# A change to a kernel

A Trainium2 kernel in raw Bass. Each change is traced through the code before it is run; then its result is given, and at the end why.

## The inputs

From the reference program:

~~~python
D_MODEL = 1024
BATCH = 1
SEQ = 512
DEPTH = 2
GRID_W = 64
NA_HEADS = 8
NA_HEAD_DIM = 64
NA_WIN_ROWS = 8
NA_WIN_COLS = 16
NA_W = NA_HEADS * NA_HEAD_DIM
RET_HEADS = 4
RET_QK_DIM = 128
RET_V_DIM = 256
RET_CHUNK = 128
RET_QK_W = RET_HEADS * RET_QK_DIM
RET_V_W = RET_HEADS * RET_V_DIM
ROPE_BASE = 10000.0
IN_SIZES = (NA_W, NA_W, NA_W, RET_QK_W, RET_QK_W, RET_V_W, RET_V_W, D_MODEL, D_MODEL)
IN_SPLITS = tuple(int(s) for s in np.cumsum(IN_SIZES)[:-1])
D_IN = int(sum(IN_SIZES))
D_FF = 2816
CONV_W = 3
PLE_DIM = 256
LN_EPS = 1e-5
GN_EPS = 1e-6
DEEPNORM_ALPHA = (2.0 * DEPTH) ** 0.25
DEEPNORM_BETA = (8.0 * DEPTH) ** -0.25
DEPTH_2 = 1
D_MIX = D_MODEL
D_POOL = D_MIX // 2
D_SSM = D_MIX - D_POOL
POOL_WINDOWS = (2, 4, 8, 16)
N_POOL_GROUPS = len(POOL_WINDOWS)
POOL_GROUP = D_POOL // N_POOL_GROUPS
SSM_GROUP = 16
N_SSM_GROUPS = D_SSM // SSM_GROUP
SSM_STATE = 64
D_FF_2 = -(-8 * D_MODEL // (3 * 256)) * 256
RMS_EPS = 1e-6
DT_MIN = 1e-3
DT_MAX = 1e-1
def setup_inputs(seed=0):
    out = dict(first_inputs(seed))
    for name, value in second_inputs(seed + 1).items():
        if name != "x":
            out[name + "_2"] = value
    return out
def setup_inputs(seed=0):
    import zlib
    import numpy as np
    out = dict(_drawn_inputs(seed))
    spreads = {}
    factors = {'na_rpb': 48.0,
     'ret_decay_b': 21.408,
     'w_branch_a': 5.518,
     'conv_b': 8.0,
     'norm_mix_2': 6.115,
     'pool_scale_2': 6.814,
     'lam_re_2': 64.0,
     'lam_im_2': 42.6,
     'log_dt_2': 43.52,
     'b_re_2': 60.344,
     'b_im_2': 60.392,
     'c_re_2': 59.288,
     'c_im_2': 59.08,
     'b_glu_2': 200.0,
     'norm_ffn_2': 16.581,
     'norm_final_2': 22.443,
     'ret_decay_f': 23.848,
     'ln1_b': 8.0,
     'ln2_b': 8.0}
    for name, (base, spread) in spreads.items():
        noise = np.random.default_rng([zlib.crc32(name.encode()), seed]).standard_normal(out[name].shape)
        drawn = base * np.exp(spread * noise) if base else spread * noise
        out[name] = __import__('jax').numpy.asarray(drawn.astype(out[name].dtype))
    for name, factor in factors.items():
        out[name] = (out[name] * factor).astype(out[name].dtype)
    return out
~~~

## The kernel

This version passes the check below. Parts that the changes do not touch are left out, as marked.

~~~python
import concourse.bass as bass
from concourse import mybir
from contextlib import ExitStack
F32 = mybir.dt.float32
F32R = mybir.dt.float32r
ALU = mybir.AluOpType
ACT = mybir.ActivationFunctionType
P = 128
T = 512
D = 1024
KT = D // P
DEPTH = 2
GRID_W, ROWS, WIN_ROWS, WIN_COLS = 64, 8, 8, 16
# ... lines 14 to 16 left out
KEYS = 4 * HC * ROWS
RET_H, RET_DK, RET_DV = 4, 128, 256
FF = 2816
FT = FF // P
PLE_T = 2
ALPHA = (2.0 * DEPTH) ** 0.25
# ... lines 23 to 28 stand in the diff
OUT0 = BR0 + BR_U
PLE0 = OUT0 + OUT_U
UP0 = PLE0 + PLE_U
DOWN0 = UP0 + UP_U
# ... lines 33 to 60 left out
NORM_C, POOLS_C, SKIP_C, BGLU_C, HALF_C, QUART_C, INV_C = 0, 24, 28, 32, 36, 38, 42
# ... lines 62 to 73 left out
OUT_ORDER, OUT_EARLY = (0, 1, 6, 7, 2, 3, 4, 5), 6
# ... lines 75 to 80 left out
def build(nc, a, out):
    ctx = ExitStack()
    with ctx:
        at = [nc.sbuf_base]
        def place(name, shape, dt=F32, offset=None):
            size = 4
            for s in shape[1:]:
                size *= s
            if offset is None:
                offset, at[0] = at[0], at[0] + (size + 31) // 32 * 32
            return nc.alloc_sbuf_tensor_at(name, shape, dt, offset=offset)
# ... lines 92 to 100 stand in the diff
        z = place("z", [P, KT, T])
        ident = place("ident", [P, P])
        mean_w = place("mean_w", [P, P])
        pick = place("pick", [P, 4, P])
# ... lines 105 to 109 left out
        decay = place("decay", [P, 2, DEPTH * RET_H])
        decay_a = place("decay_a", [P, 2 * DEPTH * RET_H])
        decay_b = place("decay_b", [P, 2 * DEPTH * RET_H])
        at[0] = (at[0] + 127) // 128 * 128
        c_at = at[0]
        rope = place("rope", [P, 2, T])
        delta = place("delta", [P, 7 * P])
        masks = place("masks", [P, 3, KEYS])
# ... lines 118 to 120 left out
        a_at = at[0]
# ... lines 122 to 137 left out
        bias = place("bias", [P, 2, KEYS], offset=z_at + 8192)
        bias_raw = place("bias_raw", [P, 2, 3 * P], offset=z_at + 12288)
        masks_raw = [place(f"masks_raw{i}", [P, 3, 3 * P], offset=o) for i, o in enumerate((a_at + 24576, z_at - KT * T * 4))]
# ... lines 141 to 144 left out
        r_lo = [place(f"r_{n}_lo", [P, T], F32R, offset=tmp_at + 6144 + 2048 * i) for i, n in enumerate("qk")]
        r_tmp = place("r_tmp", [P, T], offset=tmp_at + 10240)
        na_lo = [place(f"na_{n}_lo", [P, T], F32R, offset=tmp_at + 12288 + 2048 * i) for i, n in enumerate("qk")]
        r_v = place("r_v", [P, 4, RET_DV], F32R, offset=tmp_at + 12288)
        r_hi = [place(f"r_{n}_hi", [P, T], F32R, offset=tmp_at + 16384 + 2048 * i) for i, n in enumerate("qk")]
        sg = place("sg", [P, 2, T], offset=tmp_at + 16384)
        pt = place("pt", [P, 8, KEYS], offset=tmp_at + 20480)
        o_n = place("o_n", [P, 4, RET_DV], offset=tmp_at + 23552)
# ... lines 153 to 158 stand in the diff
        sq = [place(f"sq{i}", [P, T], offset=a_at + 8192 + 2048 * i) for i in range(4)]
        sq_out = [place(f"sq_out{i}", [P, T], offset=tmp_at + 2048 * i) for i in range(KT)]
        rstd = place("rstd", [P, T], offset=a_at + 16384)
        p_sig = [place(f"p_sig{i}", [P, T], offset=a_at + 18432 + 2048 * i) for i in range(4)]
        g_hi = place("g_hi", [P, FT, T], F32R, offset=a_at)
        g_lo = place("g_lo", [P, FT, T], F32R, offset=a_at + FT * T * 4)
        at[0] = max(at[0], a_at + 2 * FT * T * 4)
        z_sum_at = at[0]
# ... lines 167 to 232 left out
        U_BANK, S_BANK, T_BANK, Y_BANK, O_BANK = bank[0:2], bank[2:4], bank[4:6], bank[6], bank[7]
# ... lines 234 to 238 left out
        LN_SQ, LN_SHIFT = U_BANK[0][:, 0:P], S_BANK[1][:, 0:P]
        landed = [sem(f"unit_landed{i}") for i in range(RING)]
        hi_done = sem("unit_hi_done")
        lo_done = sem("unit_lo_done")
        unit_used = sem("unit_used")
# ... lines 244 to 250 stand in the diff
        delta_in, masks_in, cos_sin_in = sem("delta_in"), sem("masks_in"), sem("cos_sin_in")
        pe_params_in, decay_in = sem("ident_and_pick_in"), sem("decay_in")
        bias_in, bias_set, masks_set = sem("bias_in"), sem("bias_in_key_order"), sem("masks_in_key_order")
        na_hi, rope_hi, rope_lo, rv_hi = sem("na_qk_hi"), sem("rope_hi"), sem("rope_lo"), sem("ret_v_hi")
        pr_hi_s, pr_lo_s = sem("ret_scores_hi"), sem("ret_scores_lo")
        vt_done, v_ready = sem("v_turned"), sem("v_ready")
        dterm_copy, dtab_moved = sem("decay_rates_copied"), sem("decay_table_moved")
        dterm, dtab_ready = sem("decay_terms"), sem("decay_table_ready")
# ... lines 259 to 308 left out
        def stand(eng, passed):
            eng.sem_inc(passed, 1)
# ... lines 311 to 315 left out
        def in_key_order(copy, dst, src, done):
            for n, (block, half) in enumerate(((0, 1), (1, 0), (1, 1), (2, 0))):
                part = src[:, :, block * P:(block + 1) * P].rearrange("p m (r h c) -> p m r h c", r=ROWS, h=2)[:, :, :, half, :]
                copy(dst[:, :, 64 * n:64 * n + 64].rearrange("p m (r c) -> p m r c", r=ROWS), part).then_inc(done, 1)
# ... lines 320 to 332 left out
        def free_before(L, r, i=0):
            return L * (LAYER_R // 2) + i + r // 2 + 1
        def after_result(L, r, i=0):
            return bank_free[r % 2], free_before(L, r, i) + 1
        @block.sync
        def _(sp):
# ... lines 339 to 359 stand in the diff
                sp.dma_start(dst[:], a[src]).then_inc(params_in, 16)
            def load_halves(s, u, half):
                src = a["w"][u:u + 2][:, :, half * 4 * P:(half + 1) * 4 * P].rearrange("s p n -> p s n")
                sp.dma_start(stage[s][:, :, :].rearrange("p (s k) n -> p s (k n)", s=2), src).then_inc(landed[s], 16)
            mix_u = DEPTH * LAYER_U
            with sp.Fori(1, (mix_u + GLU_U0) // RING) as n:
                for s in range(RING):
                    sp.wait_ge(lo_done, n * RING + (s - RING + 1))
                    load(s, n * RING + s)
            for u in range(GLU_U0, GU_U0 + 2):
                s = u % RING
                sp.wait_ge(lo_done, mix_u + u - RING + 1)
# ... lines 372 to 379 left out
            with sp.Fori((mix_u + GU_U0 + 2) // RING, N_UNITS // RING) as n:
                for s in range(RING):
                    sp.wait_ge(lo_done, n * RING + (s - RING + 1))
                    load(s, n * RING + s)
            for first, end in ((0, 2), (2, 4), (4, 6), (6, 7), (7, 8)):
                sp.wait_ge(normed, MIX * 2 * KT + end)
                sp.dma_start(out[:, first:end, :], out_t[:, first:end, :]).then_inc(out_done, 16)
            sp.wait_ge(out_done, 16 * 5)
        @block.gpsimd
        def _(pool):
            def low_part(n, s):
                pool.wait_ge(hi_done, n * RING + (s + 1))
                pool.tensor_tensor(w_lo[s][:, :, :], stage[s][:, :, :], w_hi[s][:, :, :].bitcast(F32),
                                   ALU.subtract).then_inc(lo_done, 1)
# ... lines 394 to 409 left out
            def exp_rest(x, k, bits, pause):
# ... lines 411 to 414 left out
                ts(k, k, ROUND, None, ALU.subtract).then_inc(*step())
# ... lines 416 to 704 left out
        def _(pe):
# ... lines 706 to 709 left out
            def take_unit(L, u, i=0):
                pe.wait_ge(lo_done, L * LAYER_U + i + u + 1)
            def take_bank(L, r, i=0):
                pe.wait_ge(bank_free[r % 2], free_before(L, r, i))
                return U_BANK[r % 2]
            def wt(u, k):
                s = u % RING
                return w_hi[s][:, k, :], w_lo[s][:, k, :]
            def feature_unit(L, u, r, rhs, ui=0, ri=0, inside=lambda k: None):
# ... lines 719 to 723 left out
                mm.then_inc(unit_used, 1)
            def x_parts(k):
                return xh[:, k, :], xl[:, k, :]
# ... lines 727 to 729 left out
            def high_pass(dst, w, x, start):
                return pe.matmul(dst, w, x[0], start=start, stop=False)
            def low_pass(dst, w, x, stop):
                return pe.matmul(dst, w[0], x[1], start=False, stop=stop)
            def first_units(L, u, r, x_done, ui=0, ri=0, parts=x_parts, inside=lambda k: None, steps=range(2, KT + 2)):
                dst = [U_BANK[(r + i) % 2][:, :] for i in range(2)]
                for k in range(KT + 4):
                    inside(k)
                    second = [c for c in range(KT) if steps[c] == k]
                    for i, low, c in ((0, False, k), (0, True, k - 1), (1, False, second[0] if second else -1), (1, True, k - 4)):
                        if not 0 <= c < KT:
                            continue
                        if low:
                            if i == 0:
                                pe.wait_ge(x_lo, x_done + (c + 1))
                            mm = low_pass(dst[i], wt(u + i, c), parts(c), c == KT - 1)
                            if c == KT - 1:
                                mm.then_inc(unit_used, 1)
                        else:
                            if c == 0:
                                pe.wait_ge(hi_done, L * LAYER_U + ui + (u + i + 1))
                                take_bank(L, r + i, ri)
                            if i == 0:
                                pe.wait_ge(x_hi, x_done + (c + 1))
                            high_pass(dst[i], wt(u + i, c)[0], parts(c), c == 0)
# ... lines 755 to 760 stand in the diff
                    if half == 0 and b % 2 == 0:
                        take_bank(L, r + b // 2, ri)
                    dst = U_BANK[(r + b // 2) % 2][:, b % 2 * RET_DV:(b % 2 + 1) * RET_DV]
                    for k in range(4):
                        s = (u + half) % RING
                        w_pair = [x[s][:, 2 * k:2 * k + 2, :].rearrange("p f n -> p (f n)") for x in (w_hi, w_lo)]
                        c = 4 * half + k
# ... lines 768 to 774 stand in the diff
                    for r in range(2):
                        pe.wait_ge(*after_result(L, r, ri))
                        pe.wait_ge(s_free[r], it * 6 + 1)
                        pe.wait_ge(ot_read, it * 2 + (r + 1))
                    for j in range(CB):
                        keys = slice(first_key(j), first_key(j) + KEYS)
                        for n, (a_, b_) in enumerate(((0, 0), (0, 1), (1, 0))):
# ... lines 782 to 788 left out
                def turn_v():
                    pe.wait_ge(*after_result(L, 2, ri))
# ... lines 791 to 807 left out
                def pv():
# ... lines 809 to 811 left out
                    for j in range(CB):
                        for m, (cols, slot) in enumerate(key_chunks(j)):
                            for hh in range(2):
                                r0 = hh * NA_DH
# ... lines 816 to 822 stand in the diff
                feature_unit(L, 3, 3, x_parts, ui, ri)
                feature_unit(L, 4, 4, x_parts, ui, ri)
                turn_probs(0)
                turn_probs(1)
                token_units(L, 5, 5, 0, ui, ri)
                turn_probs(2)
                turn_probs(3)
                token_units(L, 5, 5, 1, ui, ri)
# ... lines 831 to 838 left out
                for r in (5, 6):
                    pe.wait_ge(*after_result(L, r, ri))
# ... lines 841 to 856 left out
            def branches(L, i):
                ui, ri = i * 8, i * 5
# ... lines 859 to 862 left out
                for m in range(4):
# ... lines 864 to 869 left out
                    mm.then_inc(unit_used if m % 2 else mid_done, 1)
# ... lines 871 to 893 left out
            def mean_square(n, total, last):
# ... lines 895 to 898 left out
                square_sum(last, False, True).then_inc(square_mean, 1)
# ... lines 900 to 1007 left out
            def mixer():
# ... lines 1009 to 1057 left out
                def half_units(u0, r0, count, ready, parts, inside=lambda u: None, together=False):
                    for u in range(count):
# ... lines 1060 to 1063 left out
                        for h, k in order:
# ... lines 1065 to 1068 left out
                            if k == SP_T - 1:
                                mm.then_inc(unit_used if h else mid_done, 1)
# ... lines 1071 to 1077 left out
                for k in range(KT + 1):
                    if k < KT:
                        pe.wait_ge(x_hi, n0 * KT + (k + 1))
                        for u in range(3):
                            high_passes(dst[u][:, :], wt(MIN_U0 + u, k), xm_parts(k), k == 0)
                    if k:
                        pe.wait_ge(x_lo, n0 * KT + k)
                        for u in range(3):
                            mm = low_pass(dst[u][:, :], wt(MIN_U0 + u, k - 1), xm_parts(k - 1), k == KT)
                            if k == KT:
                                mm.then_inc(unit_used, 1)
# ... lines 1089 to 1092 left out
                unit_tiles(3, O_BANK, range(3, KT)).then_inc(unit_used, 1)
# ... lines 1094 to 1124 left out
                first_units(MIX, GU_U0, GU_R0, (n0 + 1) * KT, inside=second_norm)
                for m in range(2, 4):
                    feature_unit(MIX, GU_U0 + m, GU_R0 + m, x_parts)
                with pe.Fori(1, FT // 2) as j:
                    for m in range(4):
                        feature_unit(MIX, GU_U0 + m, GU_R0 + m, x_parts, j * 4, j * 2)
                down(MIX, MDOWN_U0, MDOWN_R0, lambda k: (gu_lo, k + 1))
                mean_square(n0 + 2, rstd_3, sq_3[(KT - 1) % 4])
# ... lines 1133 to 1140 stand in the diff
                out_proj(L)
                ple(L)
                with pe.Fori(0, FT // 2) as j:
                    for m in range(4):
                        feature_unit(L, UP0 + m, UP_R0 + m, x_parts, j * 4, j * 2)
# ... lines 1146 to 1148 left out
        def _(act):
            copied = lambda dst, part: act.activation(dst, part, ACT.Copy)
            def round_ahead(L, u, i=0):
                n = u + 3
                s = n % RING
                act.wait_ge(landed[s], (L * (LAYER_U // RING) + n // RING + 1) * 16 + i * (16 // RING))
                act.wait_ge(unit_used, L * LAYER_U + i + (u + 1))
# ... lines 1156 to 1164 stand in the diff
                def copy_blocks(u, dst, scale, blocks):
                    unit_result(L, u, ui)
                    return act.activation(dst.rearrange("p (b r c) -> p b r c", b=blocks.shape[1], r=ROWS), blocks, ACT.Copy, scale=scale)
                def ret_score_hi(m):
                    act.wait_ge(s_free[m % 2], it * 6 + (4 + m // 2 + 2))
                    act.activation(pr_hi[:, m, :], pr[m % 2][:, :], ACT.Copy).then_inc(pr_hi_s, 1)
# ... lines 1171 to 1180 left out
                copy_blocks(0, na_q[:, :], NA_DH ** -0.5, block_view(U_BANK[0][:, :])).then_inc(na_hi, 1)
                round_ahead(L, 0, ui)
                act.wait_ge(x_lo, (L * 2 + 1) * KT)
                act.wait_ge(unit_used, L * LAYER_U + t * 12 + 1)
                act.dma_start(bias_raw[:, :, :].rearrange("p h n -> p (h n)"),
                              a["bias"][bass.ds(it, 1)].rearrange("s p n -> p (s n)")).then_inc(bias_in, 16)
                copy_blocks(1, na_k[:, :], 1.0, key_view(U_BANK[1][:, :])).then_inc(na_hi, 1)
                round_ahead(L, 1, ui)
                act.activation(warm[:, :], ln_eps[:, :], ACT.Exp)
                round_ahead(L, 2, ui)
                act.wait_ge(bias_in, it * 16 + 16)
                in_key_order(copied, bias, bias_raw, bias_set)
# ... lines 1193 to 1202 stand in the diff
                round_ahead(L, 3, ui)
                copy_out(3, r_q[:, :])
                exps(1)
                round_ahead(L, 4, ui)
# ... lines 1207 to 1209 left out
                round_ahead(L, 5, ui)
                for k, x in enumerate((r_q, r_k)):
                    act.wait_ge(rope_ready, it * 2 + (k + 1))
                    act.activation(r_hi[k][:, :], x[:, :], ACT.Copy).then_inc(rope_hi, 1)
# ... lines 1214 to 1223 stand in the diff
                    round_ahead(L, 7 + f, ui)
                    unit_result(L, 7 + f, ui)
                    act.activation(sg[:, f, :], U_BANK[(7 + f) % 2][:, :], ACT.Sigmoid).then_inc(sig_ready, 1)
                    if f == 0:
                        act.wait_ge(pv_done, it + 1)
                        act.activation(ya[:, bass.ds(t, 1), :].rearrange("p s (r b c) -> p (s r) b c", r=ROWS, b=CB),
                                       Y_BANK[:, :].rearrange("p (b r c) -> p r b c", b=CB, r=ROWS), ACT.Copy)\
# ... lines 1231 to 1233 left out
                act.activation(gn_std, gn_mv[:, :, 1], ACT.Sqrt, bias=gn_eps[:, :]).then_inc(std_ready, 1)
                for g in range(3):
# ... lines 1236 to 1238 left out
                    act.activation(gates[:, bass.ds(t * 3 + g, 1), :].rearrange("p s n -> p (s n)"),
                                   U_BANK[(9 + g) % 2][:, :], ACT.Sigmoid).then_inc(bank_free[(9 + g) % 2], 1)
            def branches(L, i):
                ui = i * 8
                it = L * 2 + i
                for g in range(2):
                    round_ahead(L, BR0 + g, ui)
                    unit_result(L, BR0 + g, ui)
                    act.activation(gates[:, bass.ds(i * 2 + (12 + g), 1), :].rearrange("p s n -> p (s n)"),
                                   U_BANK[g][:, :], ACT.Sigmoid).then_inc(bank_free[g], 1)
                for u in range(2, 4):
                    round_ahead(L, BR0 + u, ui)
                for m in range(4):
                    round_ahead(L, BR0 + 4 + m, ui)
                    act.wait_ge(merged, it * 4 + (m + 1))
                    act.activation(merged_p[:, bass.ds(i * 4 + m, 1), :].rearrange("p s n -> p (s n)"),
                                   m_tmp[m % 2][:, :], ACT.Copy).then_inc(merged_hi, 1)
            def split_branch_inputs(L):
                act.wait_ge(ya_ready, L * 4 + 4)
                act.wait_ge(ot_read, L * 8 + 10)
                act.activation(ya_hi[:, :, :], ya[:, :, :], ACT.Copy).then_inc(br_hi, 1)
                for h in range(2):
                    act.activation(yb_hi[:, 4 * h:4 * h + 4, :], yb[:, 4 * h:4 * h + 4, :], ACT.Copy).then_inc(br_hi, 1)
# ... lines 1262 to 1276 left out
            def norm(L, which):
# ... lines 1278 to 1284 left out
                act.activation(rstd[:, 0:P], rstd[:, 3 * P:4 * P], ACT.Sqrt, bias=ln_eps[:, :]).then_inc(lstd, 1)
# ... lines 1286 to 1289 left out
                elif which:
                    act.wait_ge(dterm, (L * 4 + 4) * 3 + 3)
                    act.activation(d_tab[:, :], d_next[:, :], ACT.Copy).then_inc(dtab_moved, 1)
                else:
                    round_ahead(L, PLE0)
                def mixer_high(k):
                    act.wait_ge(x_ready, n * KT + (k + 1))
                    act.activation(xm_hi[:, k, :], z[:, k, :], ACT.Copy, scale=mpar[:, NORM_C + k:NORM_C + k + 1]).then_inc(x_hi, 1)
                for k in range(KT):
                    b = lnp[:, bass.ds(L, 1), 2 * which + 1, k]
                    act.wait_ge(normed, n * KT + (k + 1))
                    if not to_mixer:
                        act.activation(xh[:, k, :], p_sig[k % 4][:, :], ACT.Identity, bias=b).then_inc(x_hi, 1)
                    act.activation(z[:, k, :], p_sig[k % 4][:, :], ACT.Identity, bias=b).then_inc(x_ready, 1)
# ... lines 1304 to 1314 left out
            def up(L, j):
                it = L * FT + j * 2
                for c in range(2):
                    for half, buf in ((0, conv_a), (1, conv_b)):
# ... lines 1319 to 1322 left out
                        act.activation(buf[c][:, :], U_BANK[half][:, :], ACT.Identity,
                                       scale=convp[:, bass.ds(L, 1), 1, ch].rearrange("p l c -> p (l c)"),
                                       bias=convp[:, bass.ds(L, 1), 3, ch].rearrange("p l c -> p (l c)")).then_inc(conv_mid, 1)
# ... lines 1326 to 1339 left out
            def mixer():
# ... lines 1341 to 1343 left out
                def b_apart(j):
# ... lines 1345 to 1348 left out
                    for h in range(2):
                        act.activation(w_b2[:, j, :, :, h, :].rearrange("p c q n -> p (c q) n"),
                                       w_b[:, j, :, :, :].rearrange("p c q n -> p (c q) n"), ACT.Copy,
                                       scale=mpar[:, HALF_C + h:HALF_C + h + 1]).then_inc(wb_apart, 1)
                def pool_out(g):
                    scale = mpar[:, POOLS_C + g:POOLS_C + g + 1]
# ... lines 1355 to 1376 left out
                for h in range(4):
                    act.activation(k_conv[:, :, :, h * 2 * SCH:(h + 1) * 2 * SCH].rearrange("p q k n -> p (q k) n"),
                                   T_BANK[0][:, 0:SP_T * BT * 2 * SCH].rearrange("p (a n) -> p a n", n=2 * SCH), ACT.Copy,
                                   scale=mpar[:, QUART_C + h:QUART_C + h + 1]).then_inc(kernel_ready, 1)
                ahead(3)
                def scan_table(q):
# ... lines 1383 to 1386 left out
                    act.activation(scan_tab[q % 2][:, :, 1:NB], st[:, 4, 4 * q:4 * q + 4].unsqueeze(2).to_broadcast([P, 4, NB - 1]),
                                   ACT.Copy).then_inc(scan_rates, 1)
# ... lines 1389 to 1399 left out
                def gate(m):
# ... lines 1401 to 1406 left out
                    act.activation(glu_sig[m % 2][:, :], U_BANK[m % 2][:, :], ACT.Sigmoid,
                                   bias=mpar[:, BGLU_C + m:BGLU_C + m + 1]).then_inc(bank_free[m % 2], 1)
                def ssm_high(m):
                    act.wait_ge(y_ssm, m + 1)
                    act.activation(mix_hi[:, SP_T + m, :], u_all[:, SP_T + m, :], ACT.Copy).then_inc(mix_hi_s, 1)
# ... lines 1412 to 1429 left out
                for m in range(KT):
# ... lines 1431 to 1433 left out
                    act.activation(xh[:, m, :], z[:, m, :], ACT.Copy,
                                   scale=mpar[:, NORM_C + KT + m:NORM_C + KT + m + 1]).then_inc(x_hi, 1)
                root(n0 + 1, rstd_2, (square_mean, 2))
                with act.Fori(0, FT // 2) as j:
                    for c in range(2):
# ... lines 1439 to 1444 left out
                        act.activation(g_hi[:, bass.ds(j * 2 + c, 1), :].rearrange("p s n -> p (s n)"), hidden[c][:, :],
                                       ACT.Copy).then_inc(gu_hi, 1)
# ... lines 1447 to 1456 left out
            act.sem_inc(bank_free[0], 1)
            act.sem_inc(bank_free[1], 1)
            act.dma_start(decay[:], a["decay"]).then_inc(decay_in, 16)
            act.wait_ge(consts_set, 2)
            act.activation(warm[:, :], ln_eps[:, :], ACT.Copy)
# ... lines 1462 to 1484 stand in the diff
                with act.Fori(0, 2) as i:
                    branches(L, i)
                sqrt_table()
                for k in range(KT):
                    round_ahead(L, OUT0 + k)
                    if k == 0:
                        act.wait_ge(p_in, L * 16 + 16)
                        act.activation(p_hi[:, :, :], p_raw[:, :, :], ACT.Copy).then_inc(p_hi_s, 1)
# ... lines 1493 to 1507 left out
                else:
                    act.wait_ge(g_lo_s, (L + 1) * FT)
                    act.dma_start(delta[:, :], a["delta"]).then_inc(delta_in, 16)
                    act.dma_start(masks_raw[1][:, :, :], a["masks"]).then_inc(masks_in, 16)
                    act.dma_start(rope[:, :, :], a["rope"]).then_inc(cos_sin_in, 16)
                for k in range(DOWN_U):
# ... lines 1514 to 1518 left out
                    if L < DEPTH - 1 and k == 8:
                        act.wait_ge(masks_in, L * 16 + 32)
# ... lines 1521 to 1528 left out
        def _(dve):
            def unit_result(L, u, i=0):
                dve.wait_ge(unit_used, L * LAYER_U + i + (u + 2))
            def decay_table(it, d_tab, d_tmp):
                dve.tensor_copy(lg_now, decay[:, :, bass.ds(it, 1)].rearrange("p d s -> p (d s)")).then_inc(dterm_copy, 1)
                dve.wait_ge(dterm_copy, it + 1)
                dve.tensor_scalar(d_tmp[:, :], delta[:, :], 0.0, lg_now[:, 1:2], ALU.min, ALU.mult).then_inc(dterm, 1)
# ... lines 1536 to 1542 stand in the diff
                    return s_free[n % 2], it * 6 + (n // 2 + 2)
                def mask_scores(p):
                    dve.wait_ge(bias_set, it * 4 + 4)
                    def add_bias(i):
                        cols = key_cols(i // 2)
                        dve.wait_ge(score_done, it * 12 + (i // 4 * 4 + i % 2 + 3))
                        dve.tensor_tensor(s_t[:, i, cols], score_tile(i // 2, i % 2)[:, score_cols(i // 2)],
                                          bias[:, i % 2, cols], ALU.add)\
# ... lines 1551 to 1575 left out
                def cross_half(k):
# ... lines 1577 to 1581 left out
                    dve.tensor_tensor(r_tmp[0:half, :], U_BANK[r % 2][half:P, :], rope[0:half, 1, :], ALU.mult).then_inc(rope_sin, 1)
                    dve.tensor_tensor(r_tmp[half:P, :], U_BANK[r % 2][0:half, :], rope[half:P, 1, :], ALU.mult)\
                        .then_inc(bank_free[r % 2], 1)
                def rotate(k, x):
                    r = 3 + k
                    dve.tensor_tensor(x[:, :], x[:, :], rope[:, 0, :], ALU.mult).then_inc(rope_cos, 1)
                    dve.wait_ge(bank_free[r % 2], free_before(L, r, ri) + 1)
# ... lines 1589 to 1591 left out
                def na_low(i, hi, scale):
                    dve.wait_ge(na_hi, it * 2 + (i + 1))
                    blocks, n, view = (CB, P, block_view) if i == 0 else (HB, 64, key_view)
                    for b in range(blocks):
                        part = slice(b * n, (b + 1) * n)
                        op = dve.scalar_tensor_tensor(out=na_lo[i][:, part].rearrange("p (r c) -> p r c", r=ROWS),
                                                      in0=view(U_BANK[i][:, :])[:, b], scalar=scale,
                                                      in1=hi[:, part].rearrange("p (r c) -> p r c", r=ROWS).bitcast(F32),
                                                      op0=ALU.mult, op1=ALU.subtract)
# ... lines 1601 to 1606 stand in the diff
                negate_max(0)
                mask_scores(2)
                mask_scores(3)
                negate_max(1)
# ... lines 1611 to 1613 left out
                rotate(0, r_q)
                cross_half(1)
                normalise(1)
                rotate(1, r_k)
# ... lines 1618 to 1623 stand in the diff
                    dve.tensor_tensor(r_v_lo[:, blocks, :].rearrange("p n c -> p (n c)"), U_BANK[r % 2][:, :],
                                      r_v[:, blocks, :].rearrange("p n c -> p (n c)").bitcast(F32), ALU.subtract)\
                        .then_inc(bank_free[r % 2], 1)
                dve.wait_ge(dtab_ready, it + 1)
# ... lines 1628 to 1632 left out
                def decayed_low(m):
                    dve.wait_ge(pr_hi_s, it * 4 + (m + 1))
                    dve.tensor_tensor(pr_lo[:, m, :], pr[m % 2][:, :], pr_hi[:, m, :].bitcast(F32), ALU.subtract).then_inc(pr_lo_s, 1)
# ... lines 1636 to 1672 left out
            def split_branch_inputs(L):
                dve.wait_ge(br_hi, L * 3 + 1)
                dve.tensor_tensor(ya_lo[:, :, :], ya[:, :, :], ya_hi[:, :, :].bitcast(F32), ALU.subtract).then_inc(br_lo, 1)
                for h in range(2):
                    dve.wait_ge(br_hi, L * 3 + (2 + h))
                    q = slice(4 * h, 4 * h + 4)
                    dve.tensor_tensor(yb_lo[:, q, :], yb[:, q, :], yb_hi[:, q, :].bitcast(F32), ALU.subtract).then_inc(br_lo, 1)
            def branches(L, i):
                ui, ri = i * 8, i * 5
# ... lines 1682 to 1684 left out
                for m in range(4):
# ... lines 1686 to 1690 left out
                    dve.tensor_tensor(g_a(m), U_BANK[r % 2][:, :], g_a(m), ALU.mult).then_inc(bank_free[r % 2], 1)
                for m in range(4):
                    r = BR_R0 + 6 + m
                    unit_result(L, BR0 + 4 + m, ui)
                    dve.tensor_tensor(g_b(m), U_BANK[r % 2][:, :], g_b(m), ALU.mult).then_inc(bank_free[r % 2], 1)
                    dve.wait_ge(bank_free[r % 2], free_before(L, r, ri) + 1)
                    dve.tensor_tensor(m_tmp[m % 2][:, :], g_a(m), g_b(m), ALU.add).then_inc(merged, 1)
                    dve.wait_ge(merged_hi, it * 4 + (m + 1))
                    dve.tensor_tensor(merged_p[:, bass.ds(i * 4 + (8 + m), 1), :].rearrange("p s n -> p (s n)"), m_tmp[m % 2][:, :],
                                      merged_p[:, bass.ds(i * 4 + m, 1), :].rearrange("p s n -> p (s n)").bitcast(F32),
                                      ALU.subtract).then_inc(merged_lo, 1)
            def residual_out(L):
# ... lines 1703 to 1705 left out
                def centre(k):
# ... lines 1707 to 1710 left out
                    scale = KT / OUT_EARLY / (ALPHA if k == KT - 1 else 1.0)
# ... lines 1712 to 1736 left out
            def norm(L, which):
# ... lines 1738 to 1750 left out
                def scale(k):
# ... lines 1752 to 1809 left out
            def residual_down(L):
# ... lines 1811 to 1833 left out
                for m in range(KT):
                    last = (m + 1) * FT - 1
# ... lines 1836 to 1959 left out
            def mixer():
# ... lines 1961 to 1997 left out
                def add_half(m, r, u, mid):
# ... lines 1999 to 2002 left out
                    dve.tensor_tensor(z[:, m, :], z[:, m, :], U_BANK[r % 2][:, :], ALU.add).then_inc(bank_free[r % 2], 1)
# ... lines 2004 to 2038 left out
                def scaled_low(k):
                    dve.wait_ge(x_hi, (n0 + 1) * KT + (k + 1))
                    dve.scalar_tensor_tensor(out=xl[:, k, :], in0=z[:, k, :], scalar=mpar[:, NORM_C + KT + k:NORM_C + KT + k + 1],
                                             in1=xh[:, k, :].bitcast(F32), op0=ALU.mult, op1=ALU.subtract).then_inc(x_lo, 1)
# ... lines 2043 to 2053 left out
                with dve.Fori(0, FT // 2) as j:
                    for c in range(2):
                        unit_result(MIX, GU_U0 + 2 * c, j * 4)
                        dve.tensor_tensor(scaled[c][:, :], U_BANK[0][:, :], rms_sb[:, :], ALU.mult).then_inc(bank_free[0], 1)
                        unit_result(MIX, GU_U0 + 2 * c + 1, j * 4)
                        dve.tensor_tensor(hidden[c][:, :], U_BANK[1][:, :], rms_sb[:, :], ALU.mult).then_inc(bank_free[1], 1)
# ... lines 2060 to 2064 left out
                        dve.tensor_tensor(g_lo[:, g, :].rearrange("p s n -> p (s n)"), hidden[c][:, :],
                                          g_hi[:, g, :].rearrange("p s n -> p (s n)").bitcast(F32), ALU.subtract).then_inc(gu_lo, 1)
                done = 0
                for m in range(KT):
                    last = (m + 1) * FT - 1
# ... lines 2070 to 2074 left out
                    dve.tensor_tensor(z[:, m, :], z[:, m, :], U_BANK[m % 2][:, :], ALU.add).then_inc(bank_free[m % 2], 1)
                last_norm(n0 + 2)
            for b in range(2):
                dve.sem_inc(s_free[b], 1)
            dve.sem_inc(ot_read, 2)
            dve.sem_inc(o_norm, 4)
            dve.memset(ln_eps[:, :], LN_EPS).then_inc(consts_set, 1)
            dve.memset(warm[:, :], 0.0).then_inc(consts_set, 1)
# ... lines 2083 to 2111 stand in the diff
                with dve.Fori(0, 2) as i:
                    branches(L, i)
                dve.wait_ge(mpar_in, 16)
                residual_out(L)
# ... lines 2116 to 2184 left out
def layout(inp):
# ... lines 2186 to 2213 left out
    masks = np.zeros((P, 3, 3, ROWS, 16), f32)
    for m, j in enumerate((0, 1, CB - 1)):
        q = 16 * j + cols
        first = np.clip(q - WIN_COLS // 2, 0, GRID_W - WIN_COLS)
# ... lines 2218 to 2220 left out
        masks[:, m] = np.tile(neg, (ROWS, 1, 1))[:, :, None, :]
# ... lines 2222 to 2261 left out
~~~

## The check

Each version is built for the chip and then run in the instruction-level simulator with its race detector on. The run must end, and the outputs must be finite and agree with the reference within bounds. A version can fail by a data race, a semaphore race, a deadlock, NaN or inf, wrong values, a read of memory that it has not written, or a refusal by the build. The simulator fills memory that was never written with NaN and refuses most reads of bytes that still belong to an earlier tile.

## Change 1, to the kernel above

~~~diff
--- before.py
+++ after.py
@@ -23,6 +23,8 @@
 LN_EPS, GN_EPS, RMS_EPS = 1e-5, 1e-6, 1e-6
 RING = 4
 UT = 8
+FIRST_PIECES = ((0, 2), (2, 4), (4, 8))
+FIRST_X = ((0, 1), (1, 2), (2, 3), (3, 4), (4, 6), (6, 8))
 ATT_U, BR_U, OUT_U, PLE_U, UP_U, DOWN_U = 4 * 12, 2 * 8, 8, 10, 2 * FT, FT
 ATT0 = 0
 BR0 = ATT0 + ATT_U
@@ -92,9 +94,11 @@
         def sem(name):
             return ctx.enter_context(nc.semaphore(name))
         at[0] = (at[0] + 31) // 32 * 32
-        stage = [place(f"stage{i}", [P, UT, P]) for i in range(RING)]
-        w_hi = [place(f"w_hi{i}", [P, UT, P], F32R) for i in range(RING)]
-        w_lo = [place(f"w_lo{i}", [P, UT, P], F32R) for i in range(RING)]
+        ring_raw = place("ring_raw", [P, RING, UT, P])
+        ring_hi = place("ring_hi", [P, RING, UT, P], F32R)
+        ring_lo = place("ring_lo", [P, RING, UT, P], F32R)
+        stage, w_hi, w_lo = ([x[:, i, :, :] for i in range(RING)] for x in (ring_raw, ring_hi, ring_lo))
+        first_raw, first_hi, first_lo = (x[:, 0:2, :, :] for x in (ring_raw, ring_hi, ring_lo))
         xh = place("xh", [P, KT, T], F32R)
         xl = place("xl", [P, KT, T], F32R)
         z_at = at[0]
@@ -153,6 +157,7 @@
         pr = [place(f"pr{i}", [P, T], offset=tmp_at + 23552 + 2048 * i) for i in range(2)]
         d_tmp = place("d_tmp", [P, 7 * P], offset=tmp_at + 23552)
         d_tab = place("d_tab", [P, 7 * P])
+        d_first_tmp = place("d_first_tmp", [P, 7 * P], offset=a_at + 40960)
         d_next = place("d_next", [P, 7 * P], offset=z_at - 4096)
         d_next_tmp = place("d_next_tmp", [P, 7 * P], offset=z_at - 8192)
         m_tmp = [place(f"m_tmp{i}", [P, T], offset=z_at + 2048 * i) for i in range(2)]
@@ -244,7 +249,9 @@
         mid_done = sem("mid_unit_result_done")
         bank_free = [sem(f"unit_bank_free{i}") for i in range(2)]
         params_in = sem("params_in")
-        x_in = [sem(f"x_in{i}") for i in range(5)]
+        x_in = [sem(f"x_in{i}") for i in range(len(FIRST_X))]
+        first_in = [sem(f"first_units_in{i}") for i in range(len(FIRST_PIECES))]
+        first_hi_s, first_lo_s = sem("first_units_hi"), sem("first_units_lo")
         consts_set = sem("consts_set")
         x_hi, x_lo = sem("x_hi"), sem("x_lo")
         decay_step = sem("decay_step")
@@ -339,21 +346,29 @@
             def load(s, u):
                 src = a["w"][u] if isinstance(u, int) else a["w"][bass.ds(u, 1)].rearrange("s p n -> p (s n)")
                 sp.dma_start(stage[s][:, :, :].rearrange("p t n -> p (t n)"), src).then_inc(landed[s], 16)
-            def load_x(i, first, end):
+            def load_x(i):
+                first, end = FIRST_X[i]
                 sp.dma_start(z[:, first:end, :], a["x"][:, first:end, :]).then_inc(x_in[i], 16)
-            load(0, 0)
-            load_x(0, 0, 1)
-            load_x(1, 1, 2)
-            load(1, 1)
-            for h in range(1, 4):
-                load_x(1 + h, 2 * h, 2 * h + 2)
+            def load_first(i):
+                first, end = FIRST_PIECES[i]
+                sp.dma_start(first_raw[:, :, first:end, :].rearrange("p s k n -> p s (k n)"),
+                             a["w"][0:2][:, :, first * P:end * P].rearrange("s p n -> p s n")).then_inc(first_in[i], 16)
+            load_first(0)
+            load_x(0)
+            load_x(1)
+            load_first(1)
+            load_x(2)
+            load_x(3)
+            load_first(2)
+            load_x(4)
+            load_x(5)
             load(2, 2)
-            sp.dma_start(delta[:, :], a["delta"]).then_inc(delta_in, 16)
             load(3, 3)
+            sp.dma_start(masks_raw[0][:, :, :], a["masks"]).then_inc(masks_in, 16)
             for dst, src in ((ident, "ident"), (pick, "pick")):
                 sp.dma_start(dst[:], a[src]).then_inc(pe_params_in, 16)
-            sp.dma_start(masks_raw[0][:, :, :], a["masks"]).then_inc(masks_in, 16)
             sp.dma_start(rope[:, :, :], a["rope"]).then_inc(cos_sin_in, 16)
+            sp.dma_start(delta[:, :], a["delta"]).then_inc(delta_in, 16)
             sp.dma_start(dt[:, 0, :], a["log_dt"]).then_inc(log_dt_in, 16)
             sp.dma_start(mpar[:, :], a["mpar"]).then_inc(mpar_in, 16)
             for dst, src in ((lnp, "lnp"), (convp, "convp")):
@@ -755,6 +770,30 @@
                             if c == 0:
                                 take_unit(L, u + i, ui)
                             high_pass(dst[i], wt(u + i, c)[1], parts(c), False)
+            def opening_units(steps):
+                for k in range(KT + 4):
+                    second = [c for c in range(KT) if steps[c] == k]
+                    for i, low, c in ((0, False, k), (0, True, k - 1), (1, False, second[0] if second else -1), (1, True, k - 4)):
+                        if not 0 <= c < KT:
+                            continue
+                        piece = [n for n, (first, _) in enumerate(FIRST_PIECES) if first == c]
+                        if low:
+                            if i == 0:
+                                pe.wait_ge(x_lo, c + 1)
+                            mm = low_pass(U_BANK[i][:, :], wt(i, c), x_parts(c), c == KT - 1)
+                            if c == KT - 1:
+                                mm.then_inc(unit_used, 1)
+                        else:
+                            if c == 0:
+                                take_bank(0, i)
+                            if i == 0:
+                                pe.wait_ge(x_hi, c + 1)
+                                if piece:
+                                    pe.wait_ge(first_hi_s, piece[0] + 1)
+                            high_pass(U_BANK[i][:, :], wt(i, c)[0], x_parts(c), c == 0)
+                            if i == 0 and piece:
+                                pe.wait_ge(first_lo_s, piece[0] + 1)
+                            high_pass(U_BANK[i][:, :], wt(i, c)[1], x_parts(c), False)
             def token_units(L, u, r, half, ui=0, ri=0):
                 take_unit(L, u + half, ui)
                 for b in range(4):
@@ -768,7 +807,7 @@
                         mm = passes(dst, (xh[:, c, b * P:(b + 1) * P], xl[:, c, b * P:(b + 1) * P]), w_pair,
                                     c == 0 and b % 2 == 0, c == KT - 1 and b % 2 == 1)
                 mm.then_inc(unit_used, 1)
-            def attention(L, t):
+            def attention(L, t, opening=False):
                 it = L * 4 + t
                 ui, ri = t * 12, t * 6
                 def scores():
@@ -816,7 +855,10 @@
                                 mm = pe.matmul(Y_BANK[r0:r0 + NA_DH, j * P:(j + 1) * P], na_v[:, slot, r0:r0 + NA_DH],
                                                pt[:, 2 * j + hh, cols], start=m == 0, stop=m == 1)
                     mm.then_inc(pv_done, 1)
-                first_units(L, 0, 0, L * 2 * KT, ui, ri, steps=(1, 2, 3, 4, 5, 7, 8, 9) if L else range(2, KT + 2))
+                if opening:
+                    opening_units(steps=(0, 1, 2, 3, 5, 7, 8, 9))
+                else:
+                    first_units(L, 0, 0, L * 2 * KT, ui, ri, steps=(1, 2, 3, 4, 5, 7, 8, 9) if L else range(2, KT + 2))
                 feature_unit(L, 2, 2, x_parts, ui, ri)
                 scores()
                 turn_v()
@@ -1133,8 +1175,9 @@
                 spread(n0 + 2, rstd_3)
             pe.sem_inc(unit_used, 1)
             pe.wait_ge(consts_set, 4)
+            attention(0, 0, opening=True)
             for L in range(DEPTH):
-                with pe.Fori(0, 4) as t:
+                with pe.Fori(0 if L else 1, 4) as t:
                     attention(L, t)
                 with pe.Fori(0, 2) as i:
                     branches(L, i)
@@ -1156,9 +1199,22 @@
                 act.activation(w_hi[s][:, :, :], stage[s][:, :, :], ACT.Copy).then_inc(hi_done, 1)
             def unit_result(L, u, i=0):
                 act.wait_ge(unit_used, L * LAYER_U + i + (u + 2))
-            def attention(L, t):
+            def decay_logs():
+                act.wait_ge(decay_in, 16)
+                flat = decay[:, :, :].rearrange("p d n -> p (d n)")
+                act.activation(decay_a[:, :], flat, ACT.Abs).then_inc(decay_step, 1)
+                act.wait_ge(decay_step, 1)
+                act.activation(decay_a[:, :], decay_a[:, :], ACT.Exp, scale=-1.0).then_inc(decay_step, 1)
+                act.wait_ge(decay_step, 2)
+                act.activation(decay_a[:, :], decay_a[:, :], ACT.Ln, bias=1.0).then_inc(decay_step, 1)
+            def attention(L, t, opening=False):
                 it = L * 4 + t
                 ui = t * 12
+                def decay_powers():
+                    act.wait_ge(dterm, it * 3 + 3)
+                    if L:
+                        act.wait_ge(dtab_moved, L)
+                    act.activation(d_tab[:, :], d_tab[:, :], ACT.Exp).then_inc(dtab_ready, 1)
                 def copy_out(u, dst):
                     unit_result(L, u, ui)
                     act.activation(dst, U_BANK[u % 2][:, :], ACT.Copy).then_inc(rope_in, 1)
@@ -1193,10 +1249,8 @@
                 v_blocks = key_view(U_BANK[0][:, :])
                 copy_blocks(2, r_tmp[:, 64:T], 1.0, v_blocks[:, 0:HB - 1])
                 copy_blocks(2, r_tmp[:, 0:64], 1.0, v_blocks[:, HB - 1:HB]).then_inc(bank_free[0], 1)
-                act.wait_ge(dterm, it * 3 + 3)
-                if L:
-                    act.wait_ge(dtab_moved, L)
-                act.activation(d_tab[:, :], d_tab[:, :], ACT.Exp).then_inc(dtab_ready, 1)
+                if not opening:
+                    decay_powers()
                 act.wait_ge(vt_done, it + 1)
                 act.activation(na_v[:, :, :].rearrange("p b n -> p (b n)"), O_BANK[:, :], ACT.Copy).then_inc(v_ready, 1)
                 exps(0)
@@ -1214,10 +1268,14 @@
                 probs_t(2)
                 probs_t(3)
                 round_ahead(L, 6, ui)
+                if opening:
+                    decay_logs()
                 unit_result(L, 6, ui)
                 for r in (5, 6):
                     act.activation(r_v[:, 2 * (r - 5):2 * (r - 4), :].rearrange("p n c -> p (n c)"), U_BANK[r % 2][:, :], ACT.Copy)\
                         .then_inc(rv_hi, 1)
+                if opening:
+                    decay_powers()
                 for m in range(4):
                     ret_score_hi(m)
                 for f in range(2):
@@ -1462,23 +1520,26 @@
             def first_high(n):
                 act.wait_ge(landed[n], 16)
                 act.activation(w_hi[n][:, :, :], stage[n][:, :, :], ACT.Copy).then_inc(hi_done, 1)
-            first_high(0)
+            def first_piece_high(i):
+                first, end = FIRST_PIECES[i]
+                act.wait_ge(first_in[i], 16)
+                act.activation(first_hi[:, :, first:end, :].rearrange("p s k n -> p s (k n)"),
+                               first_raw[:, :, first:end, :].rearrange("p s k n -> p s (k n)"), ACT.Copy).then_inc(first_hi_s, 1)
+            act.sem_inc(landed[0], 16)
+            act.sem_inc(landed[1], 16)
             for k in range(KT):
-                if k < 2 or k % 2 == 0:
-                    act.wait_ge(x_in[k if k < 2 else 1 + k // 2], 16)
+                for i, (first, _) in enumerate(FIRST_PIECES):
+                    if first == k:
+                        first_piece_high(i)
+                for i, (first, _) in enumerate(FIRST_X):
+                    if first == k:
+                        act.wait_ge(x_in[i], 16)
                 act.activation(xh[:, k, :], z[:, k, :], ACT.Copy).then_inc(x_hi, 1)
-                if k == 1:
-                    first_high(1)
+            act.sem_inc(hi_done, 2)
             first_high(2)
-            act.wait_ge(decay_in, 16)
-            flat = decay[:, :, :].rearrange("p d n -> p (d n)")
-            act.activation(decay_a[:, :], flat, ACT.Abs).then_inc(decay_step, 1)
-            act.wait_ge(decay_step, 1)
-            act.activation(decay_a[:, :], decay_a[:, :], ACT.Exp, scale=-1.0).then_inc(decay_step, 1)
-            act.wait_ge(decay_step, 2)
-            act.activation(decay_a[:, :], decay_a[:, :], ACT.Ln, bias=1.0).then_inc(decay_step, 1)
+            attention(0, 0, opening=True)
             for L in range(DEPTH):
-                with act.Fori(0, 4) as t:
+                with act.Fori(0 if L else 1, 4) as t:
                     attention(L, t)
                 split_branch_inputs(L)
                 act.dma_start(p_raw[:, :, :], a["p"][bass.ds(L, 1)].rearrange("s p k n -> p (s k) n")).then_inc(p_in, 16)
@@ -1536,7 +1597,14 @@
                 dve.tensor_scalar(d_tab[:, :], delta[:, :], 0.0, lg_now[:, 0:1], ALU.max, ALU.mult).then_inc(dterm, 1)
                 dve.wait_ge(dterm, it * 3 + 2)
                 dve.tensor_tensor(d_tab[:, :], d_tab[:, :], d_tmp[:, :], ALU.subtract).then_inc(dterm, 1)
-            def attention(L, t, last=False):
+            def decay_rates():
+                dve.wait_ge(decay_step, 3)
+                flat = decay[:, :, :].rearrange("p d n -> p (d n)")
+                dve.tensor_scalar(decay_b[:, :], flat, 0.0, None, ALU.min).then_inc(decay_step, 1)
+                dve.wait_ge(decay_step, 4)
+                dve.tensor_tensor(flat, decay_b[:, :], decay_a[:, :], ALU.subtract).then_inc(decay_step, 1)
+                dve.wait_ge(decay_step, 5)
+            def attention(L, t, opening=False, last=False):
                 it = L * 4 + t
                 ui, ri = t * 12, t * 6
                 def after_score(n):
@@ -1601,6 +1669,9 @@
                     op.then_inc(bank_free[i], 1)
                 na_low(0, na_q, NA_DH ** -0.5)
                 na_low(1, na_k, 1.0)
+                if opening:
+                    dve.wait_ge(masks_in, 16)
+                    in_key_order(dve.tensor_copy, masks, masks_raw[0], masks_set)
                 dve.wait_ge(masks_set, L * 4 + 4)
                 mask_scores(0)
                 mask_scores(1)
@@ -1618,6 +1689,10 @@
                 for k, x in enumerate((r_q, r_k)):
                     dve.wait_ge(rope_hi, it * 2 + (k + 1))
                     dve.tensor_tensor(r_lo[k][:, :], x[:, :], r_hi[k][:, :].bitcast(F32), ALU.subtract).then_inc(rope_lo, 1)
+                if opening:
+                    decay_rates()
+                    dve.wait_ge(delta_in, 16)
+                    decay_table(0, d_tab, d_first_tmp)
                 for r in (5, 6):
                     dve.wait_ge(rv_hi, it * 2 + (r - 4))
                     blocks = slice(2 * (r - 5), 2 * (r - 4))
@@ -2083,29 +2158,23 @@
             dve.memset(mean_w[:, :], 1.0 / D).then_inc(consts_set, 1)
             dve.memset(gn_eps[:, :], GN_EPS).then_inc(consts_set, 1)
             dve.memset(rms_eps[:, :], RMS_EPS).then_inc(rms_set, 1)
-            def first_low(n):
-                dve.wait_ge(hi_done, n + 1)
-                dve.tensor_tensor(w_lo[n][:, :, :], stage[n][:, :, :], w_hi[n][:, :, :].bitcast(F32), ALU.subtract).then_inc(lo_done, 1)
-            first_low(0)
+            def first_piece_low(i):
+                first, end = FIRST_PIECES[i]
+                hi, lo, raw = (x[:, :, first:end, :].rearrange("p s k n -> p s (k n)") for x in (first_hi, first_lo, first_raw))
+                dve.wait_ge(first_hi_s, i + 1)
+                dve.tensor_tensor(lo, raw, hi.bitcast(F32), ALU.subtract).then_inc(first_lo_s, 1)
             for k in range(KT):
-                if k == 2:
-                    first_low(1)
+                for i, (first, _) in enumerate(FIRST_PIECES):
+                    if first == k:
+                        first_piece_low(i)
                 dve.wait_ge(x_hi, k + 1)
                 dve.tensor_tensor(xl[:, k, :], z[:, k, :], xh[:, k, :].bitcast(F32), ALU.subtract).then_inc(x_lo, 1)
-            dve.wait_ge(decay_step, 3)
-            flat = decay[:, :, :].rearrange("p d n -> p (d n)")
-            dve.tensor_scalar(decay_b[:, :], flat, 0.0, None, ALU.min).then_inc(decay_step, 1)
-            dve.wait_ge(decay_step, 4)
-            dve.tensor_tensor(flat, decay_b[:, :], decay_a[:, :], ALU.subtract).then_inc(decay_step, 1)
-            dve.wait_ge(decay_step, 5)
+            dve.wait_ge(first_lo_s, len(FIRST_PIECES))
+            dve.sem_inc(lo_done, 2)
+            attention(0, 0, opening=True)
             for L in range(DEPTH):
                 stand(dve, dve_passed)
-                if L == 0:
-                    dve.wait_ge(delta_in, 16)
-                    decay_table(0, d_tab, d_tmp)
-                    dve.wait_ge(masks_in, 16)
-                    in_key_order(dve.tensor_copy, masks, masks_raw[0], masks_set)
-                with dve.Fori(0, 3) as t:
+                with dve.Fori(0 if L else 1, 3) as t:
                     attention(L, t)
                 attention(L, 3, last=True)
                 split_branch_inputs(L)
~~~

### Trace

1. Hunks in order.
- `FIRST_PIECES` (three k ranges) and `FIRST_X` (six x ranges) are added.
- `stage`, `w_hi`, `w_lo` become slices of `ring_raw`, `ring_hi`, `ring_lo`; `first_*` view slots 0 and 1.
- `d_first_tmp` is placed at `a_at + 40960`.
- Semaphores: `x_in` goes from five to six; new are three `first_in`, `first_hi_s`, `first_lo_s`.
- SP loads units 0 and 1 in three pieces on `first_in`; `delta` moves later.
- PE gains `opening_units` on `U_BANK[0:2]`; trip (0,0) is peeled from the loop.
- ACT gains `decay_logs`, `decay_powers`, `first_piece_high`, and `sem_inc` on `landed[0]`, `landed[1]`, `hi_done`.
- DVE moves the mask reorder, `decay_rates` and `decay_table(0, ...)` into the opening trip; `first_low` goes, `dve.sem_inc(lo_done, 2)` comes.

2. Space and shapes. Each ring tensor is 4 × 8 × 128 × 4 = 16384 bytes per partition, as four 4096-byte tiles were, so no address moves. `d_first_tmp` has an offset and does not advance `at[0]`. Piece 0 moves [128, 2, 256] on both sides, piece 2 [128, 2, 512]; the union covers k 0 to 7 of both slots. Operands are SBUF float32 in, float32r out, stepping only inside a partition.

3. Piece chain. ACT waits `first_in[i] >= 16` at k = 0, 2, 4; each semaphore carries one DMA. DVE waits `first_hi_s >= i + 1`, and ACT is its only incrementer. On PE, `piece` is non-empty at c = 0, 2, 4 and only i = 0 waits. Does unit 1 run ahead of a piece? With `steps=(0, 1, 2, 3, 5, 7, 8, 9)`, unit 1's high pass c = 0 falls in k = 0 after unit 0's, c = 2 in k = 2, c = 4 in k = 5, so both waits precede it. Its low pass uses c = k − 4: c = 5 at k = 9 (high at 7), c = 7 at k = 11 (high at 9). `start=True` is at c = 0 once per bank, and `unit_used` gets two increments, as in `first_units`.

4. x waits. ACT waits `x_in[i]` at k = 0, 1, 2, 3, 4, 6, the first index of each range, so every `z[:, k, :]` has landed before its copy.

5. `landed[0]`, `landed[1]`. ACT adds 16 to each. The next reader is `round_ahead(0, 1)`: n = 4, s = 0, threshold (0 + 1 + 1) × 16 = 32, met by ACT's 16 plus unit 4's DMA. Could the DMA's count arrive before ACT's? `load(0, 4)` waits `lo_done >= 4 + (0 − 4 + 1) = 1`, which lies behind `first_lo_s`, `first_hi_s` and ACT copies issued after the `sem_inc`. That closes it. Software and a DMA now share these semaphores; the Trainium skill's page "DMA: Bandwidth & Descriptors" advises a dedicated semaphore that is 0 at first DMA use, which is a caution here, with the arithmetic intact.

6. `hi_done`. `act.sem_inc(hi_done, 2)` is followed by `first_high(2)`, giving 3, then `round_ahead(0, 0)` giving 4, the old counts. This sequencer increment, with no wait on ACT's own copies before it, is no completion signal, so who takes values 1 or 2? `first_low` waited on 1 and 2 and is removed; `opening_units` has no `hi_done` wait. In trip t = 1, `first_units` waits 13 and 14. The increment is one jump of 2, so 3 is reachable only by both increments together.

7. `lo_done` before the change. DVE gave 1 and 2 through `first_low`, the pool gave 3 upward through `low_part`, which waits only `hi_done >= n * RING + (s + 1)`, 3 for unit 2. What ordered DVE's second increment before the pool's first? `first_low(1)` ran at k = 2 on DVE, while `first_high(2)` follows the eighth x copy on ACT; the printed lines show a wide gap in time and no wait from ACT on DVE. The call sites of `low_part` are left out.

8. `lo_done` after the change. DVE adds 2 only after issuing the `xl[:, 7, :]` subtraction (wait `x_hi >= 8`) and passing `dve.wait_ge(first_lo_s, 3)`. ACT, after the k = 7 copy, does `sem_inc(hi_done, 2)` and copies unit 2, 1024 elements. The pool then subtracts unit 2 and increments `lo_done`. No printed line makes the pool wait for DVE's increment. Can SP's first wait, `lo_done >= 1` before `load(0, 4)`, be met by the pool? By time DVE wins: its increment comes just after `x_hi` reaches 8, the pool's after an ACT copy and a pool subtraction. By ordering, no printed line forces it: `x_hi >= 8` releases DVE and ACT goes on independently. Going by the printed lines alone, either of two incrementers on different engines might satisfy value 1.

9. Consequence if the pool came first. `load(0, 4)` overwrites `stage[0]`, which `first_piece_low(2)` reads (k 4 to 7 of slots 0 and 1), and only DVE's increment carries that read's completion. Step 7 shows the same two-engine structure existed before, but there the early DVE increments each carried their own subtraction. Now the margin shrinks from six x tiles to about one copy plus one subtraction, still in DVE's favour. For value 3 (`load(2, 6)`, and `take_unit(0, 2)`): DVE's 2 plus unit 2's 1; the pool alone would need units 2, 3, 4, and unit 4 needs `round_ahead(0, 1)` behind `na_hi` work and `landed[0] >= 32`. Values 1 and 2 remain the open ones.

10. Decay chain. `decay_logs` waits `decay_in`, counts `decay_step` to 3; `decay_rates` waits 3, reaches 5; `decay_table(0, ...)` follows `delta_in >= 16` and takes `dterm` to 3; `decay_powers` waits 3. Is there a cycle? DVE reaches `decay_rates` after `rope_hi`, which ACT gives before `round_ahead(L, 6)`. ACT reaches `decay_logs` needing unit 9 landed and `unit_used >= 7`, none behind later DVE work. `rv_hi` is given before `decay_powers`, and DVE waits on it after the table. `dtab_ready >= 1` precedes DVE's score decay, and `ret_score_hi` follows `decay_powers`, so the chain is acyclic. Does the pool read `decay` or wait on `decay_step`? Those lines are left out.

11. `d_first_tmp` covers `a_at + 40960` to 44544. It replaces `d_tmp`, which aliases `pr` and `o_n` at `tmp_at + 23552`. What else sits at that offset is in lines 122 to 137, left out. `masks_raw[0]` spans `a_at + 24576` to 29184 and does not overlap. It is written before it is read, with `dterm >= 2` between.

12. Masks. The reorder waits `masks_in >= 16` and `masks_set >= 4` follows at once. The read of `masks_raw[0]` now comes later, after `na_low`; a writer of those bytes in trip 0 is not visible in the printed lines. The `rope` wait is likewise unprinted, and its DMA keeps its semaphore.

13. Loops. PE and ACT run t = 1 to 3 for L = 0, DVE 1 to 2 plus `last=True`; every trip occurs once. `stand(dve, dve_passed)` now comes after trip 0, and no printed line waits on `dve_passed`.

14. Forecast. Counts, coverage and the decay chain close on printed lines, and no fault is certain on every schedule. The riskiest new access is `load(0, 4)` into `stage[0]` against `first_piece_low(2)`; it is closed by `dve.wait_ge(first_lo_s, len(FIRST_PIECES))` before `dve.sem_inc(lo_done, 2)` whenever DVE increments first, which the timing of step 8 favours. A semaphore race on `lo_done` values 1 and 2 is the possible failure, and an alias at `a_at + 40960` ranks next. A pass is the likelier result.

Verdict before the run: it passes the check (chance of passing: 62 in 100).

### Result

The version passed the check. It also gave the right result on a Trainium2 chip.

## Why change 1 passed

A near version read memory that it had not written, or went out of bounds:

~~~text
RuntimeError: Attempt to read data for sbuf tensor w_hi0_53 (id: 10) accessed memory that's potentially conflicting with
  - first_hi_62 (line 93, 
~~~

From that version to this one:

~~~diff
--- before.py
+++ after.py
@@ -95,11 +95,9 @@
             return ctx.enter_context(nc.semaphore(name))
         at[0] = (at[0] + 31) // 32 * 32
-        ring_at = at[0]
-        stage = [place(f"stage{i}", [P, UT, P]) for i in range(RING)]
-        w_hi = [place(f"w_hi{i}", [P, UT, P], F32R) for i in range(RING)]
-        w_lo = [place(f"w_lo{i}", [P, UT, P], F32R) for i in range(RING)]
-        first_stage = place("first_stage", [P, 2, UT, P], offset=ring_at)
-        first_hi = place("first_hi", [P, 2, UT, P], F32R, offset=ring_at + RING * UT * P * 4)
-        first_lo = place("first_lo", [P, 2, UT, P], F32R, offset=ring_at + 2 * RING * UT * P * 4)
+        ring_raw = place("ring_raw", [P, RING, UT, P])
+        ring_hi = place("ring_hi", [P, RING, UT, P], F32R)
+        ring_lo = place("ring_lo", [P, RING, UT, P], F32R)
+        stage, w_hi, w_lo = ([x[:, i, :, :] for i in range(RING)] for x in (ring_raw, ring_hi, ring_lo))
+        first_raw, first_hi, first_lo = (x[:, 0:2, :, :] for x in (ring_raw, ring_hi, ring_lo))
         xh = place("xh", [P, KT, T], F32R)
         xl = place("xl", [P, KT, T], F32R)
@@ -354,5 +352,5 @@
             def load_first(i):
                 first, end = FIRST_PIECES[i]
-                sp.dma_start(first_stage[:, :, first:end, :].rearrange("p s k n -> p s (k n)"),
+                sp.dma_start(first_raw[:, :, first:end, :].rearrange("p s k n -> p s (k n)"),
                              a["w"][0:2][:, :, first * P:end * P].rearrange("s p n -> p s n")).then_inc(first_in[i], 16)
             load_first(0)
@@ -1527,5 +1525,5 @@
                 act.wait_ge(first_in[i], 16)
                 act.activation(first_hi[:, :, first:end, :].rearrange("p s k n -> p s (k n)"),
-                               first_stage[:, :, first:end, :].rearrange("p s k n -> p s (k n)"), ACT.Copy).then_inc(first_hi_s, 1)
+                               first_raw[:, :, first:end, :].rearrange("p s k n -> p s (k n)"), ACT.Copy).then_inc(first_hi_s, 1)
             act.sem_inc(landed[0], 16)
             act.sem_inc(landed[1], 16)
@@ -2163,5 +2161,5 @@
             def first_piece_low(i):
                 first, end = FIRST_PIECES[i]
-                hi, lo, raw = (x[:, :, first:end, :].rearrange("p s k n -> p s (k n)") for x in (first_hi, first_lo, first_stage))
+                hi, lo, raw = (x[:, :, first:end, :].rearrange("p s k n -> p s (k n)") for x in (first_hi, first_lo, first_raw))
                 dve.wait_ge(first_hi_s, i + 1)
                 dve.tensor_tensor(lo, raw, hi.bitcast(F32), ALU.subtract).then_inc(first_lo_s, 1)
~~~

The change writes units 0 and 1 in three pieces through a view over two ring slots, while PE reads them per slot through `wt(i, c)`, which returns `w_hi[s][:, k, :], w_lo[s][:, k, :]`. The place most likely to break is the name under which those bytes are written and read.

In the near version `first_hi` was a second tensor, placed at `offset=ring_at + RING * UT * P * 4`, on top of `w_hi0` and `w_hi1`. `first_piece_high` wrote under `first_hi`, and `opening_units` then read under `w_hi0`, which nothing had yet written. The message names that pair: a read of `w_hi0_53` conflicting with `first_hi_62`. The rule is the simulator's, shown by the message for this read: most reads of bytes that still belong to another tensor are refused. The addresses were the same, so the refusal says nothing of a chip; that version on a chip is not run.

Here `w_hi` is `x[:, i, :, :]` and `first_hi` is `x[:, 0:2, :, :]` of one tensor, `ring_hi`, and likewise for `ring_raw` and `ring_lo`. Writer and reader share one owner. The order comes from `pe.wait_ge(first_hi_s, piece[0] + 1)` and `pe.wait_ge(first_lo_s, piece[0] + 1)`. The refill of `stage[0]` waits `lo_done >= 1`, which DVE raises by 2 after `dve.wait_ge(first_lo_s, len(FIRST_PIECES))`; no printed line keeps the pool's first increment behind it.

The trace in hindsight. Steps 3 and 6 to 10 carried the forecast: piece waits, counts and the decay chain recount correctly. Step 11 was wrong to put every other tenant of `a_at + 40960` in left-out lines: the printed `g_hi` spans `a_at` to `a_at + 45056` and covers `d_first_tmp`. Step 1 noted that `first_*` view slots of the ring tensors, but no step tested under which name PE reads them, the risk the near version shows.

Steps 8 and 9 doubted `lo_done` values 1 and 2; the run raised no semaphore race, but what orders the pool's first increment stays unknown, since the `low_part` call site is left out. Step 9 was wrong to leave value 2 open for the data: the pool alone reaches it only through unit 3, whose `round_ahead(0, 0)` follows ACT's wait `unit_used >= 2`, which PE gives after its wait `first_lo_s >= 3`. Steps 7, 10, 11, 12 and 13 rested on left-out lines; the run reported no conflict at `a_at + 40960` or `masks_raw[0]` and no deadlock.

To carry over. When a change writes several ring slots through one wider view, check that the view and the per-slot operands are slices of one tensor, so that the first reader reads under the name that wrote the bytes. Then check that each piece's semaphore is waited on before that read.
